# A change to a kernel

A Trainium2 kernel in Tile. Each change is traced through the code before it is run; then its result is given, and at the end why.

## The inputs

From the reference program:

~~~python
D_MODEL = 1024
BATCH = 1
SEQ = 256
DEPTH = 1
GRID_W = 64
CTX_LEN = 256
ATT_HEADS = 8
ATT_KV_HEADS = 2
ATT_GROUP = ATT_HEADS // ATT_KV_HEADS
ATT_HEAD_DIM = 64
ATT_WIDTH = ATT_HEADS * ATT_HEAD_DIM
ATT_KV_WIDTH = ATT_KV_HEADS * ATT_HEAD_DIM
WINDOW = 128
BLOCK = 128
ROPE_BASE = 10000.0
HG_WIDTH = D_MODEL // 2
HG_EXPAND = 128
HG_HEADS = HG_WIDTH // HG_EXPAND
CHUNK = 64
D_FF = 2816
N_MOD = 9
IN_WIDTH = ATT_WIDTH + 2 * ATT_KV_WIDTH + 5 * HG_WIDTH + 2 * D_MODEL
EPS = 1e-6
NEG_INF = -1e30
DEPTH_2 = 2
N_AB_LAYERS = (DEPTH_2 + 1) // 2
N_C_LAYERS = DEPTH_2 // 2
RW_HEADS = 8
RW_HEAD_DIM = 64
RW_DIM = RW_HEADS * RW_HEAD_DIM
DECAY_LORA = 64
ICLR_LORA = 64
GATE_LORA = 128
RW_COLS = 3 * RW_DIM + 2 * DECAY_LORA + 2 * ICLR_LORA + GATE_LORA
RW_SPLITS = (RW_DIM, 2 * RW_DIM, 3 * RW_DIM, 3 * RW_DIM + DECAY_LORA, 3 * RW_DIM + 2 * DECAY_LORA,
             3 * RW_DIM + 2 * DECAY_LORA + ICLR_LORA, 3 * RW_DIM + 2 * DECAY_LORA + 2 * ICLR_LORA)
def setup_inputs(seed=0):
    out = dict(first_inputs(seed))
    for name, value in second_inputs(seed + 1).items():
        if name != "x":
            out[name + "_2"] = value
    return out
def setup_inputs(seed=0):
    import zlib
    import numpy as np
    out = dict(_drawn_inputs(seed))
    spreads = {}
    factors = {'norm_pre': 3.459,
     'norm_post': 3.553,
     'attn_sink': 8.0,
     'hgrn_lb_bwd': 2.862,
     'hgrn_norm': 7.136,
     'norm1_g_2': 2.855,
     'rw_w2_2': 3.354,
     'rw_ln_w_2': 3.634,
     'rw_ln_b_2': 3.663,
     'mla_g_qa_2': 6.811,
     'mla_g_kva_2': 3.649,
     'mla_g_q_2': 8.0,
     'mla_g_k_2': 8.0,
     'gqa_g_q_2': 6.496,
     'gqa_g_k_2': 8.0}
    for name, (base, spread) in spreads.items():
        noise = np.random.default_rng([zlib.crc32(name.encode()), seed]).standard_normal(out[name].shape)
        drawn = base * np.exp(spread * noise) if base else spread * noise
        out[name] = jnp.asarray(drawn.astype(out[name].dtype))
    for name, factor in factors.items():
        out[name] = (out[name] * factor).astype(out[name].dtype)
    return out
~~~

## The kernel

This version passes the check below. Parts that the changes do not touch are left out, as marked.

~~~python
import contextlib
import itertools
import math
import numpy as np
import concourse.bass as bass
import concourse.tile as tile
from concourse import mybir
F32 = mybir.dt.float32
BF16 = mybir.dt.bfloat16
F32R = mybir.dt.float32r
I32 = mybir.dt.int32
U32 = mybir.dt.uint32
AF = mybir.ActivationFunctionType
OP = mybir.AluOpType
AX = mybir.AxisListType
PSUM = bass.MemoryType.PSUM
D = 1024
T = 256
FF = 2816
EPS = 1e-6
RW = 1920
NE = 16
# ... lines 23 to 25 left out
def _consts():
    i = np.arange(128)
    s, t = i[:, None], i[None, :]
    same = (s // 64) == (t // 64)
# ... lines 30 to 66 left out
    rows = []
# ... lines 68 to 76 left out
    cs = np.concatenate(rows, 1).astype(np.float32)
# ... lines 78 to 84 left out
class _HT:
    def __init__(self, net, nk, ntok, name, t=None):
        self.per = 1024 // ntok
        self.tiles = [[(t or net.t)(min(self.per, nk - k), ntok, dt=F32R, name=f"{name}_{z}") for k in range(0, nk, self.per)]
                      for z in "hl"]
    def part(self, z, k, c0, n):
        return self.tiles[z][k // self.per][:, k % self.per, c0:c0 + n]
    def pair(self, k, c0, n):
        return self.part(0, k, c0, n), self.part(1, k, c0, n)
    def both(self, k, nk, c0, n):
        a = k % self.per
        return [self.tiles[z][k // self.per][:, a:a + nk, c0:c0 + n] for z in (0, 1)]
class _Net:
    def __init__(self, tc, io, dbg=None):
        self.tc, self.nc, self.io, self.dbg = tc, tc.nc, io, dbg or {}
        self.slots = None
        self.fill = self.wx = None
        self.wn = {"raw": 0, "hi": 0}
    def pool(self, name, bufs=1, **kw):
        return self.tc.tile_pool(name=name, bufs=bufs, **kw)
    @contextlib.contextmanager
    def phase(self, name, **counts):
        with self.pool(name, reuse_waits="tile") as p:
            before, self.slots = self.slots, (p, dict(dict(s=32, h=8, q=4, b=8, f=8), **counts))
            yield self.slots
            self.slots = before
# ... lines 111 to 118 left out
    def t(self, *shape, dt=F32, name="t"):
        p, counts = self.slots
        n = int(np.prod(shape))
        for size, key in ((32, "s"), (128, "h"), (256, "q"), (520, "b"), (1024, "f")):
            if n <= size:
                return p.tile([128, *shape], dt, name=name, tag="sl_" + key, bufs=counts[key])
        raise ValueError(shape)
    def ht(self, nk, ntok, name, t=None):
        return _HT(self, nk, ntok, name, t)
    def rows(self, name):
        return [self.t(1024, name=f"{name}{i}") for i in range(2)]
    def acc(self, name="acc"):
        return self.ps.tile([128, 512], F32, name=name, tag="acc", bufs=4)
    def sm(self, name="sm"):
        return self.ps.tile([128, 512], F32, name=name, tag="sm", bufs=4)
    def dram(self, shape, dt, name):
        return self.tc.dram_tile(shape, dt, name=name)
    def dma(self, out, in_):
        return self.nc.sync.dma_start(out=out, in_=in_)
    def mm(self, out, lhsT, rhs, start=True, stop=True):
        self.nc.tensor.matmul(out, lhsT=lhsT, rhs=rhs, start=start, stop=stop)
    def mm3(self, out, l, r, start, stop):
        mm = self.nc.tensor.matmul
        mm(out, lhsT=l[0], rhs=r[0], start=start, stop=False)
        mm(out, lhsT=l[0], rhs=r[1], start=False, stop=False)
        mm(out, lhsT=l[1], rhs=r[0], start=False, stop=stop)
    def tr(self, out, in_):
        self.nc.tensor.transpose(out, in_, self.ident[:in_.shape[0], :in_.shape[0]])
    def act(self, out, in_, f=AF.Copy, **kw):
        self.nc.scalar.activation(out, in_, f, **kw)
    def cp(self, out, in_):
        self.nc.vector.tensor_copy(out=out, in_=in_)
    def tt(self, out, a, b, op, e=None):
        (e or self.nc.vector).tensor_tensor(out=out, in0=a, in1=b, op=op)
    def ts(self, out, a, s1, s2, op0, op1=None, e=None):
        kw = dict(op1=op1) if op1 is not None else {}
        (e or self.nc.vector).tensor_scalar(out=out, in0=a, scalar1=s1, scalar2=s2, op0=op0, **kw)
    def stt(self, out, a, s, b, op0, op1, **kw):
        self.nc.vector.scalar_tensor_tensor(out=out, in0=a, scalar=s, in1=b, op0=op0, op1=op1, **kw)
    def red(self, out, in_, op=OP.add):
        self.nc.vector.tensor_reduce(out=out, in_=in_, axis=AX.X, op=op)
    def split(self, parts, src, e=None):
        self.act(parts[0], src)
        self.tt(parts[1], src, parts[0], OP.subtract, e)
    def rsqrt(self, ss, n, eps):
        m = ss.shape[1]
        t, r = self.t(m, name="rs_t"), self.t(m, name="rs_r")
        self.ts(t, ss, 1.0 / n, eps, OP.mult, OP.add)
        self.tt(r, t, self.mhalf[:, :m], OP.pow, e=self.nc.gpsimd)
        return r
    def row_rms(self, x, n, eps=EPS):
        ss = self.t(1, name="rms_ss")
        self.act(self.junk[:, :n], x, AF.Square, accum_out=ss)
        return self.rsqrt(ss, n, eps)
    def diag(self, r):
        dg = self.t(128, name="diag")
        self.ts(dg, self.ident, r, None, OP.mult)
        return dg
    def w_pool(self, n, extra):
        self.wn[n] += 1
        base = WBUFS[n]
        if self.wx is None or self.wn[n] % (base + extra) < base:
# ... lines 181 to 187 stand in the diff
        parts = [p.tile([128, *raw.shape[1:]], F32R, name=f"w_{z}", tag=f"w_{z}", bufs=n) for z in ("hi", "lo")]
        self.split(parts, raw, e)
        return parts
    def w(self, ap, a, b, e=None):
        raw = self.w_raw(a, b)
        self.dma(raw, ap.rearrange("(k p) f -> p k f", p=128))
        return self.w_split(raw, e)
    def w_by(self, w, e):
        return lambda k0, kn, c0, n: self.w(w[k0 * 128:(k0 + kn) * 128, c0:c0 + n], kn, n, e)
    def w_cat(self, wg, wu):
        def load(k0, kn, c0, n):
            raw = self.w_raw(kn, 512)
            for i, w in enumerate((wg, wu)):
                self.dma(raw[:, :, i * 256:(i + 1) * 256], w[k0 * 128:(k0 + kn) * 128, :].rearrange("(k p) f -> p k f", p=128))
            return self.w_split(raw)
# ... lines 203 to 206 left out
    def setup(self, es):
        nc, io = self.nc, self.io
        c = self.cpool = es.enter_context(self.pool("cpool"))
        self.ps = es.enter_context(self.pool("ps", space=PSUM))
        self.wp = es.enter_context(self.pool("wp"))
        names, _ = _consts()
        tri = c.tile([128, len(names), 128], F32, name="tri")
        self.dma(tri, io["k_tri"].rearrange("n p f -> p n f"))
        self.k = {n: tri[:, i, :] for i, n in enumerate(names)}
        self.ident = self.k["ident"]
        self.ident_r = c.tile([128, 128], F32R, name="ident_r")
        self.cp(self.ident_r, self.ident)
        self.ksm = c.tile([128, 32], F32, name="ksm")
        self.dma(self.ksm, io["k_small"])
# ... lines 221 to 223 left out
        self.cp(self.id64[0:64], self.ident[0:64, 0:64])
        self.cp(self.id64[64:128], self.ident[64:128, 64:128])
        self.junk = c.tile([128, 1024], BF16, name="junk")
        self.rw = [c.tile([128, 8, 16], F32R, name=f"rw{z}") for z in "hl"]
        self.tokr = c.tile([128, 4, 2], F32R, name="tokr")
        self.vT = c.tile([128, 128], F32, name="vT")
        with self.phase("setup", h=3):
# ... lines 231 to 246 left out
            sv = self.t(128, name="sv")
# ... lines 248 to 262 left out
    def ada(self, pool, which, w, bias, boff, ncols, tag, groups):
        rows = self.dram([2, ncols], F32, f"ada_{tag}")
        for g in range((ncols + 2047) // 2048):
            c0 = g * 2048
            nch = min(4, (ncols - c0) // 512)
            ps = self.sm()
            for k in range(8):
                raws = []
                for c2 in range(nch // 2):
                    raw = self.w_raw(2, 512)
# ... lines 273 to 295 left out
        for _ in range(n):
# ... lines 297 to 310 left out
    def gate(self, groups, j, v, post=None, scale=1.0):
        out = self.t(1024, name="gate")
        rows = groups[0][0]
        self.dma(out, _rep(rows, 128, v * rows.shape[1] + j * 1024, 1024))
        if post is not None:
            gp = self.t(1024, name="gate_post")
            self.dma(gp, _rep(post[0], 128, post[1], 1024))
            self.stt(out, out, scale, gp, OP.mult, OP.mult)
        return out
    def norm_T(self, groups, name="h"):
        tiles, cols = [], []
        for xs, gs, sh in groups:
            c0 = len(tiles) * 128
            for x in xs:
                tiles.append((x, self.diag(self.row_rms(x, D))))
            cols.append((c0, len(tiles) * 128, gs, sh))
        n = len(tiles) * 128
        ht = self.ht(8, n, name)
        for kk in range(8):
            ps = self.sm()
            for i, (x, dg) in enumerate(tiles):
                self.mm(ps[:, i * 128:(i + 1) * 128], x[:, kk * 128:(kk + 1) * 128], dg)
            h = self.t(n, name="nt_h")
            hi, lo = ht.pair(kk, 0, n)
            for c0, c1, gs, sh in cols:
                self.act(hi[:, c0:c1], ps[:, c0:c1], AF.Identity, scale=gs[:, kk:kk + 1], bias=sh[:, kk:kk + 1])
                self.ts(h[:, c0:c1], ps[:, c0:c1], gs[:, kk:kk + 1], sh[:, kk:kk + 1], OP.mult, OP.add)
            self.tt(lo, h, hi, OP.subtract, self.nc.gpsimd if kk % 2 else None)
        return ht
    def post(self, x, y, G, norm=True):
        if norm:
            self.stt(y, y, self.row_rms(y, D), G, OP.mult, OP.mult)
        else:
            self.tt(y, y, G, OP.mult)
        self.tt(x, x, y, OP.add)
    def transpose_split(self, rows, nk, name):
        ht = self.ht(nk, 256, name)
        for k2 in range(0, nk, 2):
            ps = self.sm()
            for a in range(2):
                for i in range(2):
                    self.tr(ps[:, (a * 2 + i) * 128:(a * 2 + i + 1) * 128], rows(i, k2 + a))
            self.split(ht.both(k2, 2, 0, 256), ps.rearrange("p (a t) -> p a t", a=2))
# ... lines 354 to 359 stand in the diff
            for k0 in range(0, kt, step):
# ... lines 361 to 372 stand in the diff
                    use(i, c0, n, ps[i, c0])
    def to_rows(self, y):
        def use(i, c, n, ps):
            self.cp(y[i][:, c:c + n], ps[:, :n])
        return use
    def ffn512(self, ht, w_in, w_out, y):
        gsz = 4
        for g0 in range(0, 22, gsz):
            fs = list(range(g0, min(22, g0 + gsz)))
            a_t = self.ht(len(fs), 512, "f_a")
            for f0 in fs[::2]:
                pg = {}
                for u in range(2):
                    for f in (f0, f0 + 1):
                        pg[f, u] = self.acc()
                    for kh in range(2):
# ... lines 389 to 391 left out
                        for f in (f0, f0 + 1):
                            o = (f - f0) * 128
                            for k in range(4):
                                kk = kh * 4 + k
                                self.mm3(pg[f, u], (wt[0][:, k, o:o + 128], wt[1][:, k, o:o + 128]),
                                         ht.pair(kk, 0, 512), kk == 0, kk == 7)
                for f in (f0, f0 + 1):
# ... lines 399 to 401 left out
                    self.split(a_t.pair(f - g0, 0, 512), a)
            for dh in range(2):
                po = [self.acc() for _ in range(4)]
                for i0 in range(0, len(fs), 2):
                    wt = self.w(w_out[fs[i0] * 128:fs[i0] * 128 + 256, dh * 512:(dh + 1) * 512], 2, 512)
                    self.tick()
                    for j in range(2):
                        i = i0 + j
                        for t in range(4):
                            self.mm3(po[t], a_t.pair(i, t * 128, 128), (wt[0][:, j, :], wt[1][:, j, :]), i == 0, i == len(fs) - 1)
# ... lines 412 to 452 left out
    def attend(self, npair, q_of, k_of, v_of, nk, scale, o_t, ok, sink=None, mask=None):
        nkt = nk // 128
        for pr in range(npair):
            po = self.sm("po")
            pts = [self.t(nkt, 256, name="at_pt") for _ in range(2)]
            for par, pt in enumerate(pts):
                h = 2 * pr + par
                for qt in range(2):
                    s = self.acc("at_s")
                    self.mm(s[:, :nk], q_of(h, qt), k_of(h))
                    if mask is not None:
                        c0, m = mask(qt)
# ... lines 465 to 489 left out
    def rope(self, out, x, cs, nh, hd, view=None):
        q = hd // 4
        a, b = self.t(nh, hd, name="ro_a"), self.t(nh, hd, name="ro_b")
        self.tt(a, x, cs[:, None, 0:hd].to_broadcast([128, nh, hd]), OP.mult)
        xv = x.rearrange("p h (g s q) -> p h g s q", g=2, s=2)
        bv = b.rearrange("p h (g s q) -> p h g s q", g=2, s=2)
        sv = cs[:, None, hd:2 * hd].rearrange("p o (g s q) -> p o g s q", g=2, s=2)
        for s in range(2):
            self.tt(bv[:, :, :, s, :], xv[:, :, :, 1 - s, :], sv[:, :, :, s, :].to_broadcast([128, nh, 2, q]), OP.mult)
        view = view or (lambda z: z)
        self.tt(out, view(a), view(b), OP.add)
    def head_norm(self, x, nh, hd, gain):
        t = self.t(nh, hd, name="hn_t")
        self.act(t, x, AF.Square)
        ss = self.t(nh, name="hn_ss")
        self.red(ss, t)
        r = self.rsqrt(ss, hd, EPS)
        self.tt(x, x, r[:, :, None].to_broadcast([128, nh, hd]), OP.mult)
        self.tt(x, x, gain[:, None, :].to_broadcast([128, nh, hd]), OP.mult)
    def lower_bounds(self):
        io = self.io
# ... lines 511 to 531 left out
    def mixer1(self, ht):
        nc, io = self.nc, self.io
# ... lines 534 to 541 left out
        sq, hg, q, gs = [], [], [], []
        def use(i, c, n, ps):
# ... lines 544 to 574 left out
        for d in range(2):
            cols = slice(d * 512, d * 512 + 512)
# ... lines 577 to 591 left out
        qT = self.t(4, 256, name="hqT")
        kT = [self.t(4, 256, name="hkT") for _ in range(2)]
# ... lines 594 to 617 left out
        for d in range(2):
# ... lines 619 to 627 left out
            for li, h in enumerate((128, 64, 32, 16, 8, 4, 2, 1, 0)):
                if h:
                    x = self.t(4, 256, name="hx")
                    nb = 1024 // (2 * h)
# ... lines 632 to 674 left out
        cs = self.t(2, 192, name="cs")
# ... lines 676 to 678 left out
        qr = [self.t(8, 64, name="qr") for _ in range(2)]
        kr = [self.t(2, 64, name="kr") for _ in range(2)]
# ... lines 681 to 687 left out
        ps = self.sm()
# ... lines 689 to 694 left out
        for _ in self.attend(4, lambda h, qt: aqT[64 * (h // 4):64 * (h // 4) + 64, h % 4, qt * 128:(qt + 1) * 128],
                    lambda h: akT[64 * (h // 4):64 * (h // 4) + 64, :],
                    lambda h, kt: kv[kt][:, 128 + 64 * (h // 4):192 + 64 * (h // 4)],
                    512, 0.125, o_t, 0, sink=sink, mask=mask):
# ... lines 699 to 730 left out
        ps = self.sm()
# ... lines 732 to 736 left out
        for src, n, s1, s2 in (("rw_mu_2", 15, -1.0, 1.0), ("rw_mu_2", 15, 0.5, 0.0), ("rw_k_a_2", 4, -1.0, 1.0),
                               ("mla_g_q_2", 2, 1.0, 0.0)):
# ... lines 739 to 750 left out
    def proj_T(self, ht, w, kt, blocks, use):
        for j in range(0, len(blocks), 2):
            pair = blocks[j:j + 2]
# ... lines 754 to 760 left out
        ps = self.sm()
# ... lines 762 to 766 left out
    def head_spread(self, r):
        rb = self.t(8, 64, name="hs_r")
        self.cp(rb, r[:, :, None].to_broadcast([128, 8, 64]))
        ps = self.sm()
# ... lines 771 to 776 left out
    def mixer_ab(self, ht, keep, is_x):
        nc, io = self.nc, self.io
# ... lines 779 to 781 left out
        def mixed(blocks, dst):
            def use(pair, ps):
# ... lines 784 to 825 left out
        for _ in la:
            self.tick(1)
        w_out = io["ab_w_out_2"][0]
        part = [self.t(1024, name="ab_part") for _ in range(2)]
        def use_y(i, c, n, ps):
            self.tt(part[i][:, c:c + n], ps[:, :n], part[i][:, c:c + n], OP.add)
        both = [[(0, 512), (512, 512)]]
# ... lines 833 to 836 left out
    def rwkv(self, hf, mixed, LO, sg, a2, g2, keep, is_x, orw):
# ... lines 838 to 852 left out
        kk = self.t(2, 256, name="ab_kk")
# ... lines 854 to 858 left out
        ps = self.head_spread(rr)
# ... lines 860 to 895 left out
        self.tt(ks, ks, R, OP.mult, e=pool)
        def v8(z):
            return z.rearrange("p (x t) -> p x t", x=8)
        def mk(d, l, kept):
# ... lines 900 to 1007 left out
        ps = self.sm()
# ... lines 1009 to 1013 left out
        ps = self.sm()
# ... lines 1015 to 1019 left out
        sq = self.t(2, 256, name="ab_sq")
# ... lines 1021 to 1032 left out
    def mla(self, ht, keep, is_x, om):
        nc, io = self.nc, self.io
# ... lines 1035 to 1039 left out
        kr = []
        def use(pair, ps):
            for a, (c0, n) in enumerate(pair):
# ... lines 1043 to 1052 left out
                sq, f = self.t(256, name="la_sq"), self.t(256, name="la_f")
# ... lines 1054 to 1078 left out
        def use_kv(i, c, n, ps):
            pv_ = ps.rearrange("p (h d) -> p h d", h=4)
            h0 = c // 128
# ... lines 1082 to 1084 left out
        self.proj(lat[1], (0, 128), io["mla_w_kv_up_2"][0], 256, [[(0, 512), (512, 512)]], use_kv)
        yield
        if is_x:
            cs = self.t(2, 192, name="cs")
            self.dma(cs, io["k_cs"].rearrange("(a p) f -> p a f", p=128))
            tb = []
            for n in ("mla_g_q_2", "mla_g_k_2"):
                g, t = self.row(n, 64, 32), self.t(2, 64, name="csg")
                for i in range(2):
                    self.tt(t[:, i, 0:32], cs[:, i, 128:160], g, OP.mult)
                    tv, sv, gv = [z.rearrange("p (g s q) -> p g s q", g=2, s=2) for z in (t[:, i, 32:64], cs[:, i, 160:192], g)]
                    for s in range(2):
                        self.tt(tv[:, :, s, :], sv[:, :, s, :], gv[:, :, 1 - s, :], OP.mult)
                tb.append(t)
        qT = [self.t(4, 256, name="mla_qT") for _ in range(2)]
        kTn = [self.t(4, 256, name="mla_kT") if is_x else self.zp.tile([128, 4, 256], F32, name=f"mla_kT{z}") for z in range(2)]
        for i in range(2):
            self.cp(ks[i][:, :, 64:96], kr[0][:, i, None, :].to_broadcast([128, 8, 32]))
            for z, (x_, dst) in enumerate(((qs[i], qT), (ks[i], kTn))):
                t = self.t(8, 96, name="hn_t")
                self.act(t, x_, AF.Square)
                ss = self.t(8, name="hn_ss")
                self.red(ss, t)
                r = self.rsqrt(ss, 96, EPS)
                self.tt(x_, x_, r[:, :, None].to_broadcast([128, 8, 96]), OP.mult, e=pool if z else None)
                if is_x:
                    self.rope(x_[:, :, 64:96], x_[:, :, 64:96], tb[z][:, i, :], 8, 32)
                g = col(("mla_g_q_2", 1.0) if is_x else "mla_g_q_2", z)
                for h2 in range(2):
                    ps = self.sm()
                    for h in range(4):
                        self.tr(ps[0:96, h * 128:(h + 1) * 128], x_[:, 4 * h2 + h, :])
                    self.act(dst[h2][0:96, :, i * 128:(i + 1) * 128], ps[0:96].rearrange("p (h t) -> p h t", h=4), scale=g[0:96])
            yield
        keep.setdefault("v", []).extend(vv)
        keep.setdefault("kT", []).append(kTn)
        nk = 256 * len(keep["kT"])
        keys = {}
        def k_of(h):
            if nk == 256:
                return kTn[h // 4][0:96, h % 4, :]
            if h not in keys:
                t = keys[h] = self.t(512, name="mla_kk")
                for z in range(2):
                    nc.gpsimd.tensor_copy(out=t[0:96, z * 256:(z + 1) * 256], in_=keep["kT"][z][h // 4][0:96, h % 4, :])
# ... lines 1130 to 1136 stand in the diff
        cs = self.t(2, 192, name="cs")
        self.dma(cs, io["k_cs"].rearrange("(a p) f -> p a f", p=128))
        q = [[self.t(8, 64, name="gq_q") for _ in range(2)] for _ in range(2)]
        k = [self.t(4, 64, name="gq_k") for _ in range(4)]
        v = [self.t(4, 64, name="gq_v") for _ in range(4)]
        def use(i, c, n, ps):
            pv = ps.rearrange("p (h d) -> p h d", h=8)
            if c < 1024:
                self.cp(q[i][c // 512], pv)
# ... lines 1146 to 1180 stand in the diff
            return slice(b, b + 64)
        for _ in self.attend(8, lambda h, qt: qT[h // 8][rows(h), h % 4, qt * 128:(qt + 1) * 128],
                    lambda h: kT[h // 8][rows(h), :], lambda h, kt: v[kt][:, h // 4, :], 512, 0.125, o_t, 0):
            pass
        y = self.rows("y")
        self.proj(o_t, (0, 128), io["gqa_w_out_2"][0], D, [[(0, 512), (512, 512)]], self.to_rows(y))
        return y
    def route(self, ht, n):
        nc, io = self.nc, self.io
        rb = self.row("router_b_2", 0, 16)
        p0 = self.sm()
        for k in range(8):
            self.mm3(p0[0:16, :n * 128], [r[:, k, :] for r in self.rw], ht.pair(k, 0, n * 128), k == 0, k == 7)
        lT = self.t(n * 128, name="ro_lT")
        self.cp(lT[0:16], p0[0:16, :n * 128])
        ps = self.sm()
        for i in range(n):
            self.tr(ps[:, i * 16:(i + 1) * 16], lT[0:16, i * 128:(i + 1) * 128])
# ... lines 1199 to 1201 left out
        self.tt(b, sc, rb[:, None, :].to_broadcast([128, n, 16]), OP.add)
# ... lines 1203 to 1207 left out
        self.red(gs.rearrange("p t g -> p (t g)"), pr, OP.max)
        def first(oh, vals, m, order):
            kv = key[:, :, :m]
            self.red(mx, vals, OP.max)
            self.tt(kv, vals, mx[:, :, None].to_broadcast([128, n, m]), OP.is_equal)
            self.tt(kv, kv, order[:, None, :].to_broadcast([128, n, m]), OP.mult)
            self.red(mx, kv, OP.max)
            self.tt(oh, kv, mx[:, :, None].to_broadcast([128, n, m]), OP.is_equal)
        first(sg, gs, 4, self.ksm[:, 16:20])
        self.ts(sg, sg, 1.0, 1e30, OP.subtract, OP.mult)
        self.tt(bq, bq, sg.rearrange("p t g -> p (t g)")[:, :, None].to_broadcast([128, n * 4, 4]), OP.add)
        ohs, ws = [], []
        for j in range(2):
            oh, w = self.t(n, 16, name="ro_oh"), self.t(n, name="ro_wt")
            first(oh, b, 16, self.ksm[:, 0:16])
            if j == 0:
                self.stt(b, oh, -1e31, b, OP.mult, OP.add)
            self.tt(key, oh, sc, OP.mult)
            self.red(w, key)
            ohs.append(oh)
            ws.append(w)
        den = self.t(n, name="ro_den")
        self.tt(den, ws[0], ws[1], OP.add)
        nc.vector.reciprocal(out=den, in_=den)
# ... lines 1232 to 1238 stand in the diff
            got[i] = ps
        self.proj(ht, toks, self.w_cat(wg, wu), D, [[(0, 512)]], use1)
        m = len(toks)
        a_t = self.ht(2, m * 128, "ga_a", t)
        rows = []
        for i in range(m):
            s, a = t(256, name="ga_s"), t(256, name="ga_m")
            self.act(s, got[i][:, :256], AF.Silu)
            self.tt(a, s, got[i][:, 256:], OP.mult)
            rows.append(a)
        yield
        for i in range(m):
            ps = self.sm()
# ... lines 1252 to 1257 stand in the diff
        nc, io = self.nc, self.io
        n = len(xs)
        ntok = n * 128
        nb = cap // 128
        tag = f"{l}{cap}"
# ... lines 1263 to 1270 stand in the diff
            for z in range(2):
                r = slice(z * 512, (z + 1) * 512)
                if pick:
                    for j in range(2):
                        ps = self.sm()
                        for k in range(4):
                            self.mm(ps[:, k * 128:(k + 1) * 128], ht.part(j, 4 * z + k, i * 128, 128), self.ident_r)
                        (self.cp if j else self.act)(row[j][:, r], ps)
                    continue
                ps = self.sm()
                for k in range(4):
                    for j, part in enumerate(ht.pair(4 * z + k, i * 128, 128)):
                        self.mm(ps[:, k * 128:(k + 1) * 128], part, self.ident_r, j == 0, j == 1)
                self.act(row[:, r], ps)
# ... lines 1285 to 1358 stand in the diff
                                             in_offset=bass.IndirectOffsetOnAxis(ap=idx[e * nb + b], axis=0))
                kn = min(4, et.per)
                for k0 in range(0, 8, kn):
                    ps = self.sm()
                    for k in range(kn):
                        self.tr(ps[:, k * 128:(k + 1) * 128], hg[:, (k0 + k) * 128:(k0 + k + 1) * 128])
                    self.split(et.both(k0, kn, b * 128, 128), ps[:, :kn * 128].rearrange("p (k t) -> p k t", k=kn))
            yield
# ... lines 1367 to 1392 stand in the diff
                yg = self.t(1024, name="mo_yg")
                nc.gpsimd.indirect_dma_start(out=yg, out_offset=None, in_=yd,
                                             in_offset=bass.IndirectOffsetOnAxis(ap=slot[j][:, i:i + 1], axis=0))
                if j == 0:
                    self.act(t, yg, scale=ws[j][:, i:i + 1])
                else:
                    self.stt(t, yg, ws[j][:, i:i + 1], t, OP.mult, OP.add)
            self.tt(t, t, G[i], OP.mult)
            self.tt(xs[i], xs[i], t, OP.add)
    def run(self, out):
        nc, io = self.nc, self.io
        with contextlib.ExitStack() as es:
            self.setup(es)
            rp = es.enter_context(self.pool("rp"))
            save = self.dram([4, 128, D], F32, "save")
# ... lines 1408 to 1415 left out
            def ada2(l, mods):
                return self.ada(mods, 1, io["ada_w_2"][l], io["ada_b_2"], l * 6 * D, 6 * D, f"b{l}", m2[l])
            with self.pool("mods1", side="right") as mods1:
                m1 = []
                ada1 = self.ada(mods1, 0, io["w_ada"][0], io["b_ada"], 0, 9 * D, "a", m1)
# ... lines 1421 to 1423 left out
                def gate1(j, v, sc):
                    return self.gate(m1, 3 * j + 2, v, (io["norm_post"], j * D), sc)
                with self.pool("rc", side="right") as rc:
                    xc = load("ctx", rc, "xc")
                    with self.modulating(), self.phase("p1", f=20, b=8):
                        while not m1:
                            next(ada1)
                        self.fill = itertools.chain(ada1, ada2(0, mods2))
                        ht = self.norm_T([(x,) + pre1(0, 0), (xc,) + pre1(0, 1)])
                        y = self.rows("y") + self.rows("yc")
                        self.ffn512(ht, io["ffn1_w_in"][0], io["ffn1_w_out"][0], y)
                        self.drain()
                        for v, ts_ in ((0, x), (1, xc)):
                            G = gate1(0, v, 0.5)
# ... lines 1438 to 1442 left out
                    with self.phase("p2", f=16, b=22):
                        ht = self.norm_T([(x,) + pre1(1, 0), (xc,) + pre1(1, 1)])
                        y = self.mixer1(ht)
                        G = gate1(1, 0, 1.0)
# ... lines 1447 to 1450 left out
                def pre2(l, j, v):
                    return self.pre(m2[l], 3 * j, 3 * j + 1, v, (n1, n2)[j] + 8 * l)
# ... lines 1453 to 1465 left out
                with self.phase("p3", s=8, h=2, q=2, f=4, b=6) as p3:
                    ht = self.norm_T([(x,) + pre1(2, 0)])
                    self.fill = self.within(p3, self.ffn256(ht, io["ffn2_w_in"][0], io["ffn2_w_out"][0], x))
                    with self.phase("ab1", f=10, b=20, q=8, h=6, s=24):
# ... lines 1470 to 1474 left out
                        yc, G = ab(ctx2(), 1)
                        xc = ctx2()
                        for i in range(2):
                            self.post(xc[i], yc[i], G, False)
                            self.dump(f"l00{i}", xc[i])
                            self.dma(save[2 + i], xc[i])
                    self.drain()
                    G = gate1(2, 0, 0.5)
                    for i in range(2):
                        t = self.t(1024, name="x_was")
                        self.dma(t, save[i])
                        self.stt(x[i], x[i], self.row_rms(x[i], D), G, OP.mult, OP.mult)
                        self.tt(x[i], x[i], t, OP.add)
                        self.dump(f"x3{i}", x[i])
            with self.modulating(), self.phase("ab0", f=13, b=23, q=9, h=6, s=24):
                self.fill = ada2(1, mods2)
                y, G = ab(x, 0)
                self.drain()
                for i in range(2):
                    self.post(x[i], y[i], G, False)
# ... lines 1495 to 1497 left out
            xc = [rp.tile([128, 1024], F32, name=f"c{i}") for i in range(2)]
            for i in range(2):
                self.dma(xc[i], save[2 + i])
            full = rp.tile([128, 2], F32, name="full")
            self.rest(pre2, gate2, x, xc, out, (128, 128), full)
            with self.phase("flag"):
                m, mi = self.t(1, name="fl_m"), self.t(1, dt=I32, name="fl_i")
                self.red(m, full, OP.max)
                self.cp(mi, m)
                fullest = nc.values_load(mi[0:1, 0:1], min_val=0, max_val=4 * 128)
                with self.tc.If(fullest > 128):
                    for i, t in enumerate(x + xc):
                        self.dma(t, save[i])
                    self.rest(pre2, gate2, x, xc, out, (512, 256))
    def rest(self, pre2, gate2, x, xc, out, caps, full=None):
        u = "" if full is not None else "z"
        first = full is not None
        with self.phase("mo0" + u, **(dict(f=11, b=7, q=3, h=5) if first else dict(f=24, b=6, q=3))), \
                (self.pool("wx0", reuse_waits="tile") if first else contextlib.nullcontext()) as self.wx:
            def gates(l, vs):
                for v in vs:
                    g = gate2(l, 1, v)
                    yield g
                    yield g
            self.moe(0, x + xc, [(x,) + pre2(0, 1, 0), (xc,) + pre2(0, 1, 1)], lambda: gates(0, (0, 1)), caps[0],
                     full[:, 0:1] if full is not None else None)
            for i in range(2):
                self.dump(f"m0x{i}", x[i])
# ... lines 1526 to 1533 stand in the diff
                self.dump(f"l1{i}", x[i])
        with self.phase("mo1" + u, **(dict(f=9, b=10, h=5) if first else dict(f=18, b=6))), \
                (self.pool("wx1", reuse_waits="tile") if first else contextlib.nullcontext()) as self.wx:
            self.moe(1, x, [(x,) + pre2(1, 1, 0)], lambda: gates(1, (0,)), caps[1], full[:, 1:2] if full is not None else None)
        self.wx = None
        for i in range(2):
            self.dma(out[0, i * 128:(i + 1) * 128, :], x[i])
_INS = ["x", "c", "ctx", "c_ctx", "w_ada", "b_ada", "norm_pre", "norm_post", "ffn1_w_in", "ffn1_w_out",
        "ffn2_w_in", "ffn2_w_out", "mix_w_in", "attn_sink", "hgrn_lb_fwd", "hgrn_lb_bwd", "hgrn_norm",
        "w_o_attn", "w_o_hgrn", "w_out", "c_2", "ctx_2", "c_ctx_2", "ada_w_2", "ada_b_2", "norm1_g_2",
        "norm2_g_2", "ab_w_in_2", "ab_w_out_2", "rw_mu_2", "rw_w0_2", "rw_w2_2", "rw_a0_2", "rw_a2_2",
        "rw_k_k_2", "rw_k_a_2", "rw_r_k_2", "rw_g2_2", "rw_ln_w_2", "rw_ln_b_2", "mla_g_qa_2",
        "mla_w_q_up_2", "mla_g_kva_2", "mla_w_kv_up_2", "mla_g_q_2", "mla_g_k_2", "gqa_w_in_2",
        "gqa_w_out_2", "gqa_g_q_2", "gqa_g_k_2", "router_w_2", "router_b_2", "moe_w_gate_2", "moe_w_up_2",
        "moe_w_down_2", "shared_w_gate_2", "shared_w_up_2", "shared_w_down_2"]
def kernel(**inputs):
    import concourse.bacc as bacc
    from concourse.bass_utils import run_bass_kernel_spmd
    nc = bacc.Bacc("TRN2", target_bir_lowering=False, num_devices=1)
    arrays, io = {}, {}
    data = {n: np.ascontiguousarray(inputs[n]) for n in _INS}
    data.update(_consts()[1])
    for name, a in data.items():
        arrays[f"in_{name}"] = a
        io[name] = nc.dram_tensor(f"in_{name}", a.shape, mybir.dt.from_np(a.dtype), kind="ExternalInput").ap()
    out = nc.dram_tensor("out_0", (1, T, D), F32, kind="ExternalOutput").ap()
# ... lines 1560 to 1563 left out
~~~

## The check

Each version is built for the chip and then run in the instruction-level simulator with its race detector on. The run must end, and the outputs must be finite and agree with the reference within bounds. A version can fail by a data race, a semaphore race, a deadlock, NaN or inf, wrong values, a read of memory that it has not written, or a refusal by the build. The simulator fills memory that was never written with NaN and refuses most reads of bytes that still belong to an earlier tile. Tile gives a tile its slot at its first write; tiles of one tag take their slots in the order in which the code first writes them, while other ready work may be reordered; a deadlock over slots is found when the kernel is built.

## Change 1, to the kernel above

~~~diff
--- before.py
+++ after.py
@@ -181,7 +181,7 @@
             return self.wp, base
         return self.wx, extra
     def w_raw(self, a, b):
-        p, n = self.w_pool("raw", 3)
+        p, n = self.w_pool("raw", 5)
         return p.tile([128, a, b], F32, name="w_raw", tag="w_raw", bufs=n)
     def w_split(self, raw, e=None):
         p, n = self.w_pool("hi", 1)
@@ -354,6 +354,7 @@
         return ht
     def proj(self, ht, toks, w, K, chunks, use, kofs=0):
         kt = K // 128
+        toks = [t if isinstance(t, tuple) else (ht, t) for t in toks]
         for grp in chunks:
             ps = {}
             step = max(1, min(kt, 1024 // max(n for _, n in grp)))
@@ -361,12 +362,12 @@
                 kn = min(step, kt - k0)
                 for c0, n in grp:
                     wt = w(k0, kn, c0, n) if callable(w) else self.w(w[k0 * 128:(k0 + kn) * 128, c0:c0 + n], kn, n)
-                    for i, tcol in enumerate(toks):
+                    for i, (src, tcol) in enumerate(toks):
                         if k0 == 0:
                             ps[i, c0] = self.acc()
                         for k in range(kn):
                             kk = k0 + k
-                            self.mm3(ps[i, c0][:, :n], ht.pair(kofs + kk, tcol, 128),
+                            self.mm3(ps[i, c0][:, :n], src.pair(kofs + kk, tcol, 128),
                                      (wt[0][:, k, :], wt[1][:, k, :]), kk == 0, kk == kt - 1)
             for c0, n in grp:
                 for i in range(len(toks)):
@@ -1130,7 +1131,7 @@
             return keys[h][0:96, :]
         yield from self.attend(4, lambda h, qt: qT[h // 4][0:96, h % 4, qt * 128:(qt + 1) * 128], k_of,
                     lambda h, kt: keep["v"][kt][:, h, :], nk, 96 ** -0.5, om, 0)
-    def gqa(self, ht):
+    def gqa(self, ht, hc):
         nc, io = self.nc, self.io
         w = io["gqa_w_in_2"][0]
         gq, gk = self.row("gqa_g_q_2", 0, 64), self.row("gqa_g_k_2", 0, 64)
@@ -1146,35 +1147,60 @@
             else:
                 self.cp(k[i], pv[:, 0:4])
                 self.act(v[i], pv[:, 4:8])
-        self.proj(ht, (0, 128, 256, 384), w, D, [[(1024, 512)]], use)
-        self.proj(ht, (0, 128), w, D, [[(0, 512), (512, 512)]], use)
-        qr, kr = {}, []
-        for i in range(4):
-            self.head_norm(k[i], 4, 64, gk)
-            if i < 2:
-                kr.append(self.t(4, 64, name="gq_kr"))
-                self.rope(kr[i], k[i], cs[:, i, 0:128], 4, 64)
-                for z in range(2):
-                    self.head_norm(q[i][z], 8, 64, gq)
-                    qr[i, z] = self.t(8, 64, name="gq_qr")
-                    self.rope(qr[i, z].rearrange("p (g s) d -> p s g d", s=2), q[i][z],
-                              cs[:, i, 0:128], 8, 64, lambda u: u.rearrange("p (s g) d -> p s g d", s=2))
-            else:
-                kr.append(k[i])
-        qT = [self.t(4, 256, name="gq_qT") for _ in range(2)]
-        kT = [self.t(512, name="gq_kT") for _ in range(2)]
-        for z in range(2):
+        tb = []
+        for g in (gq, gk):
+            t = self.t(2, 2, 64, name="gq_tb")
+            for i in range(2):
+                self.tt(t[:, i, 0], cs[:, i, 0:64], g, OP.mult)
+                tv, sv, gv = [z.rearrange("p (g s q) -> p g s q", g=2, s=2) for z in (t[:, i, 1], cs[:, i, 64:128], g)]
+                for s in range(2):
+                    self.tt(tv[:, :, s, :], sv[:, :, s, :], gv[:, :, 1 - s, :], OP.mult)
+            tb.append(t.rearrange("p i u d -> p i (u d)"))
+        both = [(ht, 0), (ht, 128), (hc, 0), (hc, 128)]
+        def norm(xs, nh):
+            ss = self.t(len(xs) * nh, name="gq_ss")
+            for j, x in enumerate(xs):
+                sq = self.t(nh, 64, name="gq_sq")
+                self.act(sq, x, AF.Square)
+                self.red(ss[:, j * nh:(j + 1) * nh], sq)
+            r = self.rsqrt(ss, 64, EPS)
+            for j, x in enumerate(xs):
+                self.tt(x, x, r[:, j * nh:(j + 1) * nh, None].to_broadcast([128, nh, 64]), OP.mult)
+        qT, kT = {}, []
+        def turn_q(z):
+            norm([q[0][z], q[1][z]], 8)
+            qr = []
+            for i in range(2):
+                qr.append(self.t(8, 64, name="gq_qr"))
+                self.rope(qr[i].rearrange("p (g s) d -> p s g d", s=2), q[i][z],
+                          tb[0][:, i], 8, 64, lambda u: u.rearrange("p (s g) d -> p s g d", s=2))
+            qT[z] = self.t(4, 256, name="gq_qT")
             for a2 in range(2):
                 ps = self.sm()
                 for a in range(2):
                     for i in range(2):
                         h0 = 4 * a2 + 2 * a
-                        self.tr(ps[:, (a * 2 + i) * 128:(a * 2 + i + 1) * 128], qr[i, z][:, h0:h0 + 2, :].rearrange("p h d -> p (h d)"))
+                        self.tr(ps[:, (a * 2 + i) * 128:(a * 2 + i + 1) * 128], qr[i][:, h0:h0 + 2, :].rearrange("p h d -> p (h d)"))
                 self.act(qT[z][:, 2 * a2:2 * a2 + 2, :], ps.rearrange("p (a t) -> p a t", a=2))
+        self.proj(ht, (0, 128), w, D, [[(0, 512)]], use)
+        turn_q(0)
+        self.proj(None, both, w, D, [[(1024, 512)]], use)
+        norm(k, 4)
+        kr = []
+        for i in range(4):
+            kr.append(self.t(4, 64, name="gq_kr"))
+            if i < 2:
+                self.rope(kr[i], k[i], tb[1][:, i], 4, 64)
+            else:
+                self.tt(kr[i], k[i], gk[:, None, :].to_broadcast([128, 4, 64]), OP.mult)
+        for z in range(2):
             ps = self.sm()
             for i in range(4):
                 self.tr(ps[:, i * 128:(i + 1) * 128], kr[i][:, 2 * z:2 * z + 2, :].rearrange("p h d -> p (h d)"))
+            kT.append(self.t(512, name="gq_kT"))
             self.cp(kT[z], ps)
+        self.proj(ht, (0, 128), w, D, [[(512, 512)]], use)
+        turn_q(1)
         o_t = self.ht(8, 256, "gq_o")
         def rows(h):
             b = 64 * ((h // 4) % 2)
@@ -1232,7 +1258,7 @@
         for w in ws:
             self.tt(w, w, den, OP.mult)
         return ohs, ws
-    def gated(self, ht, toks, wg, wu, wd, use, t=None):
+    def gated(self, ht, toks, wg, wu, wd, use, t=None, late=False):
         t = t or self.t
         got = {}
         def use1(i, c, n, ps):
@@ -1252,6 +1278,8 @@
             for f in range(2):
                 self.tr(ps[:, f * 128:(f + 1) * 128], rows[i][:, f * 128:(f + 1) * 128])
             self.split(a_t.both(0, 2, i * 128, 128), ps[:, :256].rearrange("p (f t) -> p f t", f=2))
+        if late:
+            yield
         chunks = [[(0, 512), (512, 512)]] if m <= 2 else [[(0, 512)], [(512, 512)]]
         self.proj(a_t, [i * 128 for i in range(m)], self.w_by(wd, self.nc.gpsimd), 256, chunks, use)
     def moe(self, l, xs, groups, G, cap, full=None):
@@ -1263,8 +1291,49 @@
         ht = self.norm_T(groups, "mo_ht")
         pick = nb == 1 and n == 2
         hd = None if pick else self.dram([ntok, D], F32, f"mo_hd{tag}")
-        G = list(G())
         yd = self.dram([NE * cap, D], F32, f"mo_yd{tag}")
+        ohs, ws = self.route(ht, n)
+        mk, rk = self.t(n, 16, name="mo_mk"), self.t(n, 16, name="mo_rk")
+        self.tt(mk, ohs[0], ohs[1], OP.add)
+        ps = self.sm()
+        for i in range(n):
+            for j in range(i + 1):
+                self.mm(ps[:, i * 16:(i + 1) * 16], self.k["us"] if j == i else self.k["ones"], mk[:, j, :], j == 0, j == i)
+        if full is not None:
+            for j in range(n):
+                self.mm(ps[:, n * 16:(n + 1) * 16], self.k["ones"], mk[:, j, :], j == 0, j == n - 1)
+            self.red(full, ps[:, n * 16:(n + 1) * 16], OP.max)
+        eb = self.t(16, name="mo_eb")
+        self.ts(eb, self.ksm[:, 0:16], -float(cap), 16.0 * cap, OP.mult, OP.add)
+        self.ts(rk, ps[:, :n * 16].rearrange("p (t e) -> p t e", t=n), float(cap - 1), None, OP.min)
+        self.tt(rk, rk, eb[:, None, :].to_broadcast([128, n, 16]), OP.add)
+        slot = [self.t(n, dt=I32, name="mo_slot") for _ in range(2)]
+        sf, rq = self.t(n, name="mo_sf"), self.t(n, 16, name="mo_rq")
+        self.stt(rq, ps[:, :n * 16].rearrange("p (t e) -> p t e", t=n), 1.0, mk, OP.add, OP.mult)
+        self.ts(rq, rq, 1.0, None, OP.subtract)
+        idx, hots = [], {}
+        def pick_out(z):
+            pi = None if pick else self.sm()
+            for b in range(nb):
+                rb = rq[:, :, 4 * z:4 * z + 4]
+                if b:
+                    rb = self.t(n, 4, name="mo_rb")
+                    self.ts(rb, rq[:, :, 4 * z:4 * z + 4], 128.0 * b, None, OP.subtract)
+                hot = []
+                for i in range(n):
+                    hot.append(self.t(4, 128, dt=F32R, name="mo_hot"))
+                    hots[z, i] = hot[i]
+                    self.tt(hot[i], rb[:, i, :, None].to_broadcast([128, 4, 128]),
+                            self.k["iota"][:, None, :].to_broadcast([128, 4, 128]), OP.is_equal)
+                for e in range(0 if pick else 4):
+                    for i in range(n):
+                        c = 2 * (e * nb + b)
+                        self.mm(pi[:, c:c + 2], hot[i][:, e, :], self.tokr[:, i, :], i == 0, i == n - 1)
+            if not pick:
+                it = self.t(4 * nb, dt=I32, name="mo_idx")
+                self.cp(it, pi[:, :8 * nb].rearrange("p (c u) -> p c u", u=2)[:, :, 0])
+                idx.extend(it[:, c:c + 1] for c in range(4 * nb))
+        pick_out(0)
         rows = []
         for i in range(n):
             row = [self.t(1024, dt=F32R, name="mo_rows") for _ in range(2)] if pick else self.t(1024, name="mo_row")
@@ -1285,74 +1354,36 @@
             rows.append(row)
             if not pick:
                 self.dma(hd[i * 128:(i + 1) * 128, :], row)
-        ohs, ws = self.route(ht, n)
-        mk, rk = self.t(n, 16, name="mo_mk"), self.t(n, 16, name="mo_rk")
-        self.tt(mk, ohs[0], ohs[1], OP.add)
-        ps = self.sm()
-        for i in range(n):
-            for j in range(i + 1):
-                self.mm(ps[:, i * 16:(i + 1) * 16], self.k["us"] if j == i else self.k["ones"], mk[:, j, :], j == 0, j == i)
-        if full is not None:
-            for j in range(n):
-                self.mm(ps[:, n * 16:(n + 1) * 16], self.k["ones"], mk[:, j, :], j == 0, j == n - 1)
-            self.red(full, ps[:, n * 16:(n + 1) * 16], OP.max)
-        eb = self.t(16, name="mo_eb")
-        self.ts(eb, self.ksm[:, 0:16], -float(cap), 16.0 * cap, OP.mult, OP.add)
-        self.ts(rk, ps[:, :n * 16].rearrange("p (t e) -> p t e", t=n), float(cap - 1), None, OP.min)
-        self.tt(rk, rk, eb[:, None, :].to_broadcast([128, n, 16]), OP.add)
-        slot = [self.t(n, dt=I32, name="mo_slot") for _ in range(2)]
-        sf, rq = self.t(n, name="mo_sf"), self.t(n, 16, name="mo_rq")
-        self.stt(rq, ps[:, :n * 16].rearrange("p (t e) -> p t e", t=n), 1.0, mk, OP.add, OP.mult)
-        self.ts(rq, rq, 1.0, None, OP.subtract)
-        idx = []
-        hots = {}
-        for z in range(4):
-            pi = self.sm()
-            for b in range(nb):
-                rb = rq[:, :, 4 * z:4 * z + 4]
-                if b:
-                    rb = self.t(n, 4, name="mo_rb")
-                    self.ts(rb, rq[:, :, 4 * z:4 * z + 4], 128.0 * b, None, OP.subtract)
-                hot = []
-                for i in range(n):
-                    hot.append(self.t(4, 128, dt=F32R, name="mo_hot"))
-                    hots[z, i] = hot[i]
-                    self.tt(hot[i], rb[:, i, :, None].to_broadcast([128, 4, 128]),
-                            self.k["iota"][:, None, :].to_broadcast([128, 4, 128]), OP.is_equal)
-                if pick:
-                    continue
-                for e in range(4):
-                    for i in range(n):
-                        c = 2 * (e * nb + b)
-                        self.mm(pi[:, c:c + 2], hot[i][:, e, :], self.tokr[:, i, :], i == 0, i == n - 1)
-            if pick:
-                continue
-            it = self.t(4 * nb, dt=I32, name="mo_idx")
-            self.cp(it, pi[:, :8 * nb].rearrange("p (c u) -> p c u", u=2)[:, :, 0])
-            idx += [it[:, c:c + 1] for c in range(4 * nb)]
-        for j in range(2):
-            self.tt(ohs[j], ohs[j], rk, OP.mult)
-            self.red(sf, ohs[j])
-            self.cp(slot[j], sf)
+        def find_slots():
+            for j in range(2):
+                self.tt(ohs[j], ohs[j], rk, OP.mult)
+                self.red(sf, ohs[j])
+                self.cp(slot[j], sf)
         def use_shared(i, c, w_, p):
             t = self.t(512, name="mo_sh")
             self.tt(t[:, :w_], p[:, :w_], G[i][:, c:c + w_], OP.mult)
             self.tt(xs[i][:, c:c + w_], xs[i][:, c:c + w_], t[:, :w_], OP.add)
         shared = self.gated(ht, [i * 128 for i in range(n)], io["shared_w_gate_2"][l], io["shared_w_up_2"][l],
-                            io["shared_w_down_2"][l], use_shared)
+                            io["shared_w_down_2"][l], use_shared, late=True)
         def own(*shape, dt=F32, name="t"):
-            return self.wx.tile([128, *shape], dt, name=name, bufs=2)
+            return self.wx.tile([128, *shape], dt, name=name, bufs=4 if pick and name[:4] == "mo_e" else 2)
         t = own if nb == 1 else self.t
+        ets = {}
         def expert(e):
-            et = self.ht(8, cap, "mo_e", t)
-            for k0 in range(0, 8 if pick else 0, 4):
-                for j, part in enumerate(et.both(k0, 4, 0, 128)):
-                    ps = self.sm()
-                    for k in range(4):
-                        c = slice((k0 + k) * 128, (k0 + k + 1) * 128)
-                        for i in range(n):
-                            self.mm(ps[:, k * 128:(k + 1) * 128], rows[i][j][:, c], hots[e // 4, i][:, e % 4, :], i == 0, i == n - 1)
-                    (self.cp if j else self.act)(part, ps.rearrange("p (k t) -> p k t", k=4))
+            if not pick:
+                ets[e] = self.ht(8, cap, "mo_e", t)
+            elif e % 2 == 0:
+                ets[e] = ets[e + 1] = self.ht(8, 256, "mo_e", t)
+                for k0 in range(0, 8, 2):
+                    for j, part in enumerate(ets[e].both(k0, 2, 0, 256)):
+                        ps = self.sm()
+                        for k in range(2):
+                            c = slice((k0 + k) * 128, (k0 + k + 1) * 128)
+                            for i in range(n):
+                                self.mm(ps[:, k * 256:(k + 1) * 256], rows[i][j][:, c],
+                                        hots[e // 4, i][:, e % 4:e % 4 + 2, :].rearrange("p e t -> p (e t)"), i == 0, i == n - 1)
+                        (self.cp if j else self.act)(part, ps.rearrange("p (k t) -> p k t", k=2))
+            et = ets.pop(e)
             for b in range(0 if pick else nb):
                 hg = t(1024, name="mo_hg")
                 nc.gpsimd.indirect_dma_start(out=hg, out_offset=None, in_=hd,
@@ -1367,26 +1398,36 @@
             yr = [t(1024, name="mo_yr") for _ in range(nb)]
             def use(i, c, n_, p):
                 (self.act if c else self.cp)(yr[i][:, c:c + n_], p[:, :n_])
-            yield from self.gated(et, [b * 128 for b in range(nb)], io["moe_w_gate_2"][l, e], io["moe_w_up_2"][l, e],
+            cols = [e % 2 * 128] if pick else [b * 128 for b in range(nb)]
+            yield from self.gated(et, cols, io["moe_w_gate_2"][l, e], io["moe_w_up_2"][l, e],
                                   io["moe_w_down_2"][l, e], use, t)
             for b in range(nb):
                 nc.scalar.dma_start(out=yd[e * cap + b * 128:e * cap + (b + 1) * 128, :], in_=yr[b])
         if nb > 1:
-            for g in [shared] + [expert(e) for e in range(NE)]:
-                for _ in g:
+            for z in range(1, 4):
+                pick_out(z)
+            find_slots()
+            for _ in range(2):
+                next(shared)
+            for e in range(NE):
+                for _ in expert(e):
                     pass
         else:
-            next(shared)
-            live = []
+            live = [shared]
             for e in range(NE + 2):
                 if e < NE:
                     live.append(expert(e))
-                if e == 1:
-                    for _ in shared:
-                        pass
+                if e < NE and e % 4 == 1 and e < 13:
+                    pick_out(e // 4 + 1)
+                if e == 2:
+                    live.remove(shared)
+                    find_slots()
                 for g in live[::-1]:
                     if next(g, self) is self:
                         live.remove(g)
+        G = list(G())
+        for _ in shared:
+            pass
         for i in range(n):
             t = self.t(1024, name="mo_t")
             for j in range(2):
@@ -1526,8 +1567,7 @@
                 self.dump(f"m0c{i}", xc[i])
         self.wx = None
         with self.phase("gq" + u, f=18, b=16, q=11):
-            ht = self.norm_T([(x,) + pre2(1, 0, 0), (xc,) + pre2(1, 0, 1)])
-            y = self.gqa(ht)
+            y = self.gqa(self.norm_T([(x,) + pre2(1, 0, 0)]), self.norm_T([(xc,) + pre2(1, 0, 1)]))
             G = gate2(1, 0, 0)
             for i in range(2):
                 self.post(x[i], y[i], G, False)
~~~

### Trace

1. The diff, hunk by hunk.
 - `w_raw`: the extra raw ring in `wx` goes from 3 to 5.
 - `proj`: `toks` may hold (source, column) pairs.
 - `gqa(ht, hc)`: adds the `gq_tb` tables, `norm`, `turn_q`, and a new order of projections. It touches tags `sl_s`, `sl_q`, `sl_b`, `sl_f` and the PSUM tags `acc` and `sm`.
 - `gated(late=)`: adds a second yield.
 - `moe`: routing comes before the rows. `pick_out(z)`, `find_slots` and `G` come later. Experts gather in pairs into 256-column `mo_e` tiles with `bufs=4`.
 - `rest`: two `norm_T` calls replace one. The line `self.phase("gq" + u, f=18, b=16, q=11)` is unchanged context.

2. `w_raw`. A raw tile in `proj` is 2 x 512 fp32, 4 KiB per partition, so `wx` grows by 8 KiB. In `mo1`, `mo_e_h` and `mo_e_l` go from 2 to 4 buffers of 4 KiB, another 16 KiB. `WBUFS`, `mods2` and parts of `cpool` are left out, so no total can be formed. This place stays open, with no finding.

3. `proj`. Does a plain integer column still work? `(ht, t)` wraps it. With `both`, every entry is a tuple, so passing `None` as `ht` is never dereferenced. `src.pair(kofs + kk, tcol, 128)` with tcol 0 or 128 lies inside a 256-token tile. Four `acc` tiles for (1024,512) match `bufs=4`. Closed.

4. `moe` generator schedule with nb = 1.
 - At e=0, expert 0 stage 1 runs, then shared's gate/up part.
 - At e=1, `pick_out(1)`, expert 1 stage 1, expert 0 stage 2, then shared's transposes up to `if late: yield`.
 - At e=2, `live.remove(shared)`, after exactly two steps of it.
 - `pick_out` runs for z=1,2,3 at e=1,5,9, ahead of experts 4, 8 and 12.
 - `G = list(G())` precedes `for _ in shared`, where `use_shared` reads `G[i]`.
 
 All names are written before they are read.

5. `mo0` slots (n=4, h=5). Between routing and e=2 the `sl_h` holders are `ohs` x2, `rk`, `rq` and briefly `mk`: five. The `ga_m` rows need four `sl_q` slots and q is 3. Can the first be freed? Its reader is a transpose into an `sm` tile. The `sm` tiles ahead of it belong to `pick_out(1)` and expert 1's transposes, which need `sl_b`, `sl_s` and `wx` tiles but no `sl_q`. That work can run early, so the ring moves. Closed.

6. `mo1` pairs. `ht(8, 256)` has `per` = 4, so two tiles per tag per pair, and 4 buffers hold two pairs. The third pair, at loop e+4, needs the first pair's readers, the last of which is expert e+1's gate step at loop e+2, already emitted. The output `ps[:, k * 256:(k + 1) * 256]` for k=0,1 fills one 512-column bank. The rhs is two adjacent 128-wide hots in F32R, as are the rows. Column `e % 2 * 128` picks the right half. Closed.

7. `moe` with nb > 1, cap 512. `sl_f` holders are shared's `a_t` 2, `et` 8, `hg` 1, expert `a_t` 2 and `yr` 4, 17 of 24. With cap 256 the two `a_t` pairs take 4 of 6 `sl_b`. Closed.

8. `gqa` tags by size. `t()` sends n<=256 to `sl_q`, which has 11 slots in this phase.
 - `gq_k` (4,64) = 256: `sl_q`, four tiles.
 - `gq_v`: `sl_q`, four tiles.
 - `gq_tb` (2,2,64) = 256: `sl_q`, two tiles, new.
 - `ro_a` and `ro_b` for the keys, (4,64): `sl_q`. `gq_kr`: `sl_q`.
 - `gq_q`, `gq_qr`, the query `ro_a`/`ro_b` and `gq_kT` (512): `sl_b`. `gq_qT` (1024): `sl_f`.

9. Count of `sl_q` in code order. `tb[0]` and `tb[1]` are written first. `turn_q(0)` uses `sl_b`, `sl_s` and `sl_f` only. The (1024,512) projection writes k0,v0,...,k3,v3, giving 2+8 = 10 held. `norm(k, 4)` writes `gq_sq` of size 256 in the eleventh slot and frees it after `self.red`, four times. That works.

10. First key rope, i=0: `self.rope(kr[i], k[i], tb[1][:, i], 4, 64)`. Its first write, `self.tt(a, x, ...)`, takes slot 11. Its next, `self.tt(bv[:, :, :, s, :], xv..., sv..., OP.mult)`, needs a twelfth. Can any holder go first?
 - `ro_a` is read by `self.tt(out, view(a), view(b), OP.add)`, which needs `ro_b`.
 - k[0] is read by the blocked write.
 - k[1] is read by a later rope, and k[2], k[3] by multiplies into `kr[2]`, `kr[3]`. Those outputs are `sl_q` tiles behind `ro_b` in first-write order.
 - v[0..3] are read in `attend`, after kT, which needs every `kr`.
 - `tb[1]` is read by this rope.

11. `tb[0]` remains. Its last reader is the rope of `turn_q(1)`. Could that run early, since other ready work may be reordered? The third projection's `use` writes `q[i][1]`, an `sl_b` tile whose first write follows those of `kT[0]` and `kT[1]`, also `sl_b`. `self.cp(kT[z], ps)` needs transposes of `kr[0..3]`. First writes within `sl_b` keep code order, so `q[i][1]` waits for `kT`, `kT` for `kr`, `kr[0]` for `ro_b`, and `ro_b` for `tb[0]`. The circle is closed.

12. Cross-check against the passing code. There the same rope held k 4 + v 4 + a + b = 10, and `kr[0]` made 11, which matches q=11. Once `ro_b` is written k[0] can be freed, so the new minimum is 10 + 2 = 12 against 11. Two tables were added while the count stayed.

13. Arithmetic of `gqa`. Folding the gain into cos, and the swapped gain `gv[:, :, 1 - s, :]` into sin, equals rope after gain. Context keys take `gk` directly. The values would be right if the kernel ran.

14. Weighing. The slot cycle in phase `gq` does not depend on timing: twelve `sl_q` tiles must be alive where eleven exist, and the only outside release sits behind the same work through `sl_b`. It would be found at build. The SBUF growth in step 2 is a possible refusal that cannot be totalled. The forecast is a deadlock over slots, at the first key rope of `gqa`.

Verdict before the run: it deadlocks (chance of passing: 4 in 100).

### Result

The version deadlocked.

~~~text
DeadlockException: Deadlock detected!
Tile w_hi_19451 (needed by I-19453, InstActivation from kernel.py::148) is waiting for a slot of tag 'w_hi' (without tag= or offset=, a tile's tag is its name) of pool 'wp' (bufs=2); all of that tag's slots are held by w_hi_19411, w_hi_19431.
Tile w_raw_19521 (needed by I-19522, InstDMACopy from kernel.py::137) is waiting for a slot of tag 'w_raw' (without tag= or offset=, a tile's tag is its name) of pool 'wp' (bufs=4); all of that tag's slots are held by w_raw_19449, w_raw_19467, w_raw_19485, w_raw_19503.
Tile ro_b_18609 (needed by I-18611, InstTensorTensor from kernel.py::152) is waiting for a slot of tag 'sl_q' of pool 'gq' (bufs=11); all of that tag's slots are held by gq_k_18316, gq_k_18317, gq_k_18318, gq_k_18319, gq_tb_18324, gq_tb_18331, gq_v_18320, gq_v_18321, gq_v_18322, gq_v_18323, ro_a_18608.
If the tiles on a line above must be live at the same time, raise bufs= for their tag or give some of them another tag.
  line 1600, in kernel: with tile.TileContext(nc, schedule_with_timeline_sim=True) as tc:
~~~

## Trying a fix

Steps 8 to 12 found this fault: `ro_b_18609` needs a twelfth `sl_q` slot of pool 'gq' (bufs=11), held by four `gq_k`, four `gq_v`, two `gq_tb` and `ro_a_18608`. The `w_hi` and `w_raw` lines are downstream. The repair must supply the missing slot.

~~~diff
--- before.py
+++ after.py
@@ -1567,5 +1567,5 @@
                 self.dump(f"m0c{i}", xc[i])
         self.wx = None
-        with self.phase("gq" + u, f=18, b=16, q=11):
+        with self.phase("gq" + u, f=18, b=16, q=12):
             y = self.gqa(self.norm_T([(x,) + pre2(1, 0, 0)]), self.norm_T([(xc,) + pre2(1, 0, 1)]))
             G = gate2(1, 0, 0)
~~~

With twelve slots `ro_b` can be written; the blocked writes then free k[0] for `kr[0]`. The second rope again peaks at twelve: two tables, three keys, four values, `kr[0]`, `ro_a`, `ro_b`. The same line serves phase `gqz`. The cost is 1 KiB per partition, in a phase without the `wx` ring. What remains is the untotalled space of `mo1` and a fault there that the deadlock may have hidden; both look unlikely. Chance of passing: 88 in 100.

The patched version passed the check.

The run confirms that one more slot is enough in `gq`: with only that count changed, the waits of `w_hi` and `w_raw` went too, so they were downstream. The patched version was not run on a chip. The patch cures the fault for the check, adds no ordering, and gives up 1 KiB per partition and no part of the change.

## Why change 1 failed

A tile takes its slot at its first write, as the section on the check states, and a tag has only `bufs` slots, as the message shows. Before the change no `gq_tb` stood beside the keys and values, so the same rope held ten tiles with both temporaries and left one slot spare. `kr[0]` could take that slot, or k[0]'s after the last write of `ro_b`.

On a chip. The build stops while the instructions are being ordered, so no program exists and nothing reaches a chip.

The trace in hindsight. The forecast was right. Steps 9 to 11 decided it. Step 12 is off on the passing kernel: `kr[0]` need not be an eleventh tile there, because k[0] can leave first, as the step itself says for the new minimum. By the count, ten slots would have been enough at this rope before the change; after it, twelve are. Step 2 left the SBUF total open because `WBUFS` and other lines are left out. The patched version keeps the larger `w_raw` and `mo_e` rings, adds one `sl_q` slot and builds, so that doubt is settled for it. Its pass also agrees with the closings of step 5 on `mo0`, step 6 on the paired gathers and step 13 on the folded gains, though no run tested those hunks alone.

To carry over. When a change adds tiles that live across a stage and size classes choose the tag, recount the live tiles of that class at the stage's peak, including rope temporaries, against the phase's count. Then check whether the last reader of every tile that holds a slot sits behind the blocked write, by data or through the first-write order of a tag.
